# A change to a kernel

A Trainium2 kernel in raw Bass. Each change is traced through the code before it is run; then its result is given, and at the end why.

## The inputs

From the reference program:

~~~python
D_MODEL = 1024
BATCH = 1
SEQ = 512
DEPTH = 1
DEC_BATCH = 8
DEC_SEQ = 1
PAST_LEN = 4096
PAGE_SIZE = 128
MIX_WIDTH = D_MODEL
LRU_WIDTH = MIX_WIDTH // 2
LRU_HEADS = 8
LRU_HEAD_DIM = LRU_WIDTH // LRU_HEADS
CONV_WIDTH = 4
LRU_C = 8.0
MLA_WIDTH = MIX_WIDTH - LRU_WIDTH
MLA_HEADS = 8
QK_NOPE_DIM = 64
QK_ROPE_DIM = 32
QK_HEAD_DIM = QK_NOPE_DIM + QK_ROPE_DIM
V_HEAD_DIM = MLA_WIDTH // MLA_HEADS
Q_LORA_RANK = 256
KV_LORA_RANK = 128
ROPE_THETA = 10000.0
ATTN_SCALE = QK_HEAD_DIM ** -0.5
D_FF = 2816
FFN_CONV_WIDTH = 3
Q_BLOCK = 128
EPS = 1e-6
IN_COLS = 2 * LRU_WIDTH + Q_LORA_RANK + KV_LORA_RANK + QK_ROPE_DIM
IN_SPLITS = (LRU_WIDTH, 2 * LRU_WIDTH, 2 * LRU_WIDTH + Q_LORA_RANK,
             2 * LRU_WIDTH + Q_LORA_RANK + KV_LORA_RANK)
kernel_name = 'hymba_rglru_mla_convffn_adaln_step'
~~~

The reference program's inputs, by name, type and shape:

~~~text
x_prompt: float32 [1, 512, 1024]
x_sample: float32 [8, 1, 1024]
cache_kv_latent: float32 [1, 320, 128, 128]
cache_k_rope: float32 [1, 320, 128, 32]
state_lru_h: float32 [1, 8, 512]
state_lru_conv: float32 [1, 8, 3, 512]
state_ffn_conv: float32 [1, 8, 2, 5632]
page_table: int32 [8, 32]
c_prompt: float32 [1, 1024]
c_sample: float32 [8, 1024]
w_ada: float32 [1, 1024, 6144]
b_ada: float32 [1, 6144]
norm1_g: float32 [1, 1024]
w_in: float32 [1, 1024, 1440]
lru_conv_w: float32 [1, 4, 512]
lru_conv_b: float32 [1, 512]
lru_w_a: float32 [1, 8, 64, 64]
lru_b_a: float32 [1, 512]
lru_w_x: float32 [1, 8, 64, 64]
lru_b_x: float32 [1, 512]
lru_lambda: float32 [1, 512]
q_lora_norm_g: float32 [1, 256]
w_uq: float32 [1, 256, 768]
q_nope_norm_g: float32 [1, 64]
q_rope_norm_g: float32 [1, 32]
kv_lora_norm_g: float32 [1, 128]
k_rope_norm_g: float32 [1, 32]
w_ukv: float32 [1, 128, 1024]
k_nope_norm_g: float32 [1, 64]
lru_out_norm_g: float32 [1, 512]
mla_out_norm_g: float32 [1, 512]
w_o: float32 [1, 1024, 1024]
norm2_g: float32 [1, 1024]
w_up: float32 [1, 1024, 5632]
ffn_conv_w: float32 [1, 3, 5632]
ffn_conv_b: float32 [1, 5632]
w_down: float32 [1, 2816, 1024]
~~~

## The kernel

This version passes the check below. Parts that the changes do not touch are left out, as marked.

~~~python
import math
from contextlib import ExitStack
import concourse.bass as bass
from concourse import mybir
F32 = mybir.dt.float32
FR = mybir.dt.float32r
I32 = mybir.dt.int32
ALU = mybir.AluOpType
ACT = mybir.ActivationFunctionType
AX = mybir.AxisListType
RMAX = bass.bass_isa.ReduceOp.max
P = 128
D = 1024
KT = D // P
NP, NS = 512, 8
T = NP + NS
H = T // 2
LT = 4
LW = LT * P
HEADS = 8
NOPE, ROPE, VD = 64, 32, 64
QK = NOPE + ROPE
# ... lines 23 to 100 left out
        self.eng, self.sem, self.n, self.base = eng, sem, 0, 0
# ... lines 102 to 107 left out
    def seq(self, ins):
        self.need(self.did(ins))
# ... lines 110 to 138 left out
def job(n):
    return n % 4 + 4 * (USED[n % 4] + n // 4)
# ... lines 141 to 144 left out
J_NQ, J_NKV, J_QS, J_GR, J_WT, J_QST, J_QA, J_SPREAD, J_NLRU = [J_IN[name] for name in ("nq", "nkv", "qs", "gr", "wt", "qst", "qa", "spread", "nlru")]
# ... lines 146 to 152 left out
NG = 8
GT = [4] * NG
UNIT = NG + KTILES
def unit_jobs():
    order = []
    for g in range(NG):
        order.append(("t", g + 2) if g + 2 < NG else ("tn", g + 2 - NG))
        order += [("k", 4 * g + n) for n in range(GT[g])]
    assert len(order) == UNIT
    return {x: n for n, x in enumerate(order)}
UJ = unit_jobs()
def key_job(u, kind, n):
    if kind == "t" and n < 2:
        return n if u == 0 else 2 + UNIT * (u - 1) + UJ["tn", n]
    x = UJ[kind, n]
    if u == NS - 1:
        x -= (x > UJ["tn", 0]) + (x > UJ["tn", 1])
    return 2 + UNIT * u + x
KEY_JOBS = UNIT * NS
RECURRENT_AT = ((1, 2), (2, 2), (4, 0), (4, 2))
BANKS = (("qt", "ns", "mt", "mb", "s1"),
         ("kt", "s20", "s3", "p20", "pv", "nk", "p3", "p1", "mix"))
# ... lines 175 to 177 left out
def bank_jobs():
    at = [{}, {}]
    for b in range(2):
        for u in range(NS + 1):
            for name in BANKS[b]:
                if name in OF_FORMER and u > 0 or name in OF_FIRST and u == 0 or name not in OF_FORMER + OF_FIRST and u < NS:
# ... lines 184 to 193 stand in the diff
J_Y = [job(DOWN0 + KT + n) for n in (1, 2, 3, 5)]
J_YL, J_YS = job(DOWN0 + KT + 4), job(DOWN0 + KT + 6)
def up_job(n):
    return job(UP0 + n)
def build(nc, t):
    with ExitStack() as ctx:
        def sb(name, shape, dt=F32):
            return ctx.enter_context(nc.sbuf_tensor(name, shape, dt))
        def parts_at(name, shape, at):
            size = 4 * math.prod(shape[1:])
            return [nc.alloc_sbuf_tensor_at(f"{name}_{part}", shape, FR, offset=at + n * size) for n, part in enumerate(("high", "low"))]
        def sem(name):
            return ctx.enter_context(nc.semaphore(name))
# ... lines 207 to 212 left out
        hT = sb("hT", [P, KT, T])
        sq_at = -(-nc.sbuf_base // 32) * 32
        sq = sb("sq", [P, KT, T])
        rs = sb("rs", [P, T])
# ... lines 217 to 227 left out
        RW = sb("RW", [P, 12288])
# ... lines 229 to 234 left out
        ident, ones = C("ident"), C("ones")
        def pr(name, k=0, n=1, rows=(0, P)):
            return par[rows[0]:rows[1], ROWS[name] + k:ROWS[name] + k + n]
# ... lines 238 to 296 left out
        sq_all = sq[:, :, :].rearrange("p k n -> p (k n)")
        qtok = sq_all[:, 0:4 * HEADS * QK].rearrange("p (a n) -> p a n", a=4)
        headq, headk = sq_all[:, 3072:3584], sq_all[:, 3584:4096]
        qs_sq = RW[:, 12096:12288]
        query_sq = RW[:, 11328:12096]
        key_sq = [RW[:, 11328:11840], RB[:, 8336:8848]]
        lru_sq = hT[:, LT:KT, :]
# ... lines 304 to 312 left out
        hpt = nc.alloc_sbuf_tensor_at("head_probs_turned", [P, 4, NP], F32, offset=bd_at)
        hp = RW[:, 10752:10752 + 10 * P]
        recH = nc.alloc_sbuf_tensor_at("recurrent_high", [P, LT, T], FR, offset=bd_at)
        recL = nc.alloc_sbuf_tensor_at("recurrent_low", [P, LT, T], FR, offset=behind_at)
        assert 2 * LT * P + 3 * T >= LT * T and 5 * 160 + 2 * LW + 720 >= LT * T
        mxH, mxL = parts_at("mixed", [P, LT, T], rb_at)
# ... lines 319 to 324 stand in the diff
        woL1 = nc.alloc_sbuf_tensor_at("first_output_weights3", [P, KT, P], FR, offset=sq_at + 4 * 3120)
        wo_high = [woH0[:, :, :], woH1[:, :, :]] + [woH[:, m % 2, :, :] for m in range(2, KT)]
        wo_low = [woL0[:, :, :], woL1[:, :, :]] + [woL[:, m % 2, :, :] for m in range(2, KT)]
        woR = [RB[:, n:n + KT * P].rearrange("p (k n) -> p k n", k=KT) for n in (4176, 5200, 6256)]
        n_lat = ALLT * P
        n_kr = 36 * ROPE
        lat = [RW[:, e * n_lat:e * n_lat + KTILES * P].rearrange("p (c d) -> p c d", c=KTILES) for e in (1, 0)]
        kr_ = [RW[:, 2 * n_lat + e * n_kr:2 * n_lat + (e + 1) * n_kr].rearrange("p (c d) -> p c d", c=36) for e in range(2)]
# ... lines 333 to 340 left out
        wup = RW[:, 0:4096].rearrange("p (c k n) -> p c k n", c=2, k=2 * KT)
        wuH, wuL = parts_at("up_weights", [P, 2 * KT, P], rw_at + 4 * 4096)
        wdn = RW[:, 0:2 * FT * P].rearrange("p (c k n) -> p c k n", c=2, k=FT)
# ... lines 344 to 346 left out
        UU = [RW[:, 8192 + 2 * UW * e:8192 + 2 * UW * (e + 1)].rearrange("p (g n) -> p g n", g=2) for e in range(2)]
        CV = [RW[:, 8192 + 4 * UW + T * g:8192 + 4 * UW + T * (g + 1)] for g in range(2)]
        GE = RW[:, 8192 + 4 * UW + 2 * T:8192 + 4 * UW + 3 * T]
# ... lines 350 to 352 left out
        ft_tok = sq[0:4 * FT, :, :].rearrange("p k n -> p (k n)")[:, 1536:1536 + 5 * P]
        assert 2 * FT * P <= KT * T + 1536
        ps = [ctx.enter_context(nc.psum_tensor(f"ps{i}", [P, 2, 512], F32)) for i in range(4)]
        psum_full = [sem(f"psum_full{i}") for i in range(4)]
        psum_free = [sem(f"psum_free{i}") for i in range(4)]
        def halves(j, rows=(0, P)):
            return ps[j % 4][rows[0]:rows[1], :, 0:H]
        def flat(j):
            return ps[j % 4][:, :, :].rearrange("p a b -> p (a b)")
# ... lines 362 to 381 left out
        s_sq = sem("squares_done")
        s_rs = sem("rstd_done")
# ... lines 384 to 398 left out
        s_mix = sem("mixed_done")
# ... lines 400 to 418 left out
        s_pd = sem("decode_prob_sums_done")
        s_wkn = sem("key_weights_in")
        s_tailz = sem("prob_tails_cleared")
        s_krk = sem("rope_key_rows_set")
        s_msk = sem("scores_masked")
        s_sm = sem("decode_score_steps")
        s_d8 = sem("decode_residual_scaled")
        s_pads = sem("conv_pads_cleared")
        s_ut = sem("last_rows_kept")
# ... lines 428 to 434 stand in the diff
        s_smhi = sem("samples_mixed_high")
        s_smlo = sem("samples_mixed_low")
        s_wup = [sem(f"w_up_in{e}") for e in range(2)]
        s_whi = sem("mlp_weights_high")
        s_wlo = sem("mlp_weights_low")
        s_mhi = sem("mixed_high")
        s_mlo = sem("mixed_low")
# ... lines 442 to 446 left out
        s_rlo = sem("recurrent_low")
# ... lines 448 to 473 left out
        key_free = [sem(f"key_slot_free{i}") for i in range(3)]
        bank_full = [sem(f"head_bank_full{i}") for i in range(2)]
        bank_free = [sem(f"head_bank_free{i}") for i in range(2)]
        def full(eng, j, lap=0):
            eng.wait_ge(psum_full[j % 4], j // 4 + 1 + lap)
        def claim(eng, j, lap=0):
            if j // 4 >= 1 or not isinstance(lap, int):
                eng.wait_ge(psum_free[j % 4], j // 4 + lap)
        def free_value(j, lap=0):
            return j // 4 + 1 + lap
# ... lines 484 to 487 left out
        def kfull(eng, j):
            eng.wait_ge(key_full[j % 3], j // 3 + 1)
        def kfree(eng, j):
            eng.wait_ge(key_free[j % 3], j // 3 + 1)
# ... lines 492 to 495 left out
        def bfree(eng, name, u):
            eng.wait_ge(bank_free[BANK[name]], BJ[BANK[name]][name, u] + 1)
# ... lines 498 to 510 left out
        def _(sp):
# ... lines 512 to 569 left out
            for a in range(5):
                sp.wait_ge(psum_free[(J_LOUT[a]) % 4], free_value(J_LOUT[a]))
# ... lines 572 to 575 left out
            for a in range(5, 7):
                sp.wait_ge(psum_free[(J_LOUT[a]) % 4], free_value(J_LOUT[a]))
# ... lines 578 to 605 left out
            def last_rows():
                sp.wait_ge(psum_free[J_FT % 4], free_value(J_FT))
# ... lines 608 to 619 left out
            for n in range(4):
                sp.wait_ge(psum_free[J_Y[n] % 4], free_value(J_Y[n]))
                sp.dma_start(t["o_y_p"][0, P * n:P * n + P, 0:D - P], y_tok[n][:, 0:D - P]).then_inc(s_out, 16)
            sp.wait_ge(psum_free[J_YL % 4], free_value(J_YL))
            sp.dma_start(t["o_y_p"].rearrange("b (n p) d -> p (b n) d", p=P)[:, :, D - P:D], y_last).then_inc(s_out, 16)
            sp.wait_ge(psum_free[J_YS % 4], free_value(J_YS))
# ... lines 626 to 629 left out
        def _(pool):
            nc.gpsimd.memset(BD[:, :, :, :], 0.0).then_inc(s_bdz, 1)
            def add_squares(first, n, squares, added):
                for k in range(1, n):
                    pool.wait_ge(s_sq, squares + k + 1)
                    if k > 1:
                        pool.wait_ge(s_nsum, added + k - 1)
                    nc.gpsimd.tensor_tensor(sq[:, first, :], sq[:, first, :], sq[:, first + k, :], ALU.add).then_inc(s_nsum, 1)
# ... lines 638 to 647 left out
            def fetch(dst, src, rows, done):
                nc.gpsimd.indirect_dma_start(dst.rearrange("p c d -> p (c d)"), None, src, bass.IndirectOffsetOnAxis(ap=rows, axis=0)).then_inc(done, 16)
# ... lines 650 to 660 left out
            for k in range(1, LT):
                pool.wait_ge(s_sq, KT + 4 + k + 1)
                if k > 1:
                    pool.wait_ge(s_lrn, k - 1)
                nc.gpsimd.tensor_tensor(lru_sq[:, 0, :], lru_sq[:, 0, :], lru_sq[:, k, :], ALU.add).then_inc(s_lrn, 1)
            def low_latents(u, g):
                j = key_job(u, "t", g)
                pool.wait_ge(s_tT, NG * u + g + 1)
                kfree(pool, j)
                r = (NG * u + g) % 3
                nc.gpsimd.tensor_tensor(latL[:, r, :], turned[:, r, 0:4 * P], latH[:, r, :].bitcast(F32), ALU.subtract).then_inc(s_lo, 1)
            def recurrent_low(k):
                if k == 0:
# ... lines 674 to 679 stand in the diff
                nc.gpsimd.tensor_tensor(wo_low[m], woR[m], wo_high[m].bitcast(F32), ALU.subtract).then_inc(s_wflo, 1)
            pool.wait_ge(s_mix, LT)
            for g in range(2):
                low_latents(0, g)
            for u in range(NS):
                for g in range(NG):
                    if 0 < u < NS - 1 and g == 1:
                        kfull(pool, key_job(u - 1, "t", NG - 1))
                        cached_keys((u + 1) % 2, u + 1)
                    if g + 2 < NG:
                        low_latents(u, g + 2)
                    elif u < NS - 1:
# ... lines 692 to 709 stand in the diff
                        pool.wait_ge(psum_free[(up_job(2 * e + g)) % 4], free_value(up_job(2 * e + g), i))
                        nc.gpsimd.tensor_copy(UT[:, :, bass.ds(FT * g + 2 * i + e, 1)], UU[e][:, g, NP:UW].unsqueeze(2)).then_inc(s_ut, 1)
        @block.tensor
        def _(pe):
            mm = nc.tensor.matmul
            def tr(out, in_, n):
                return nc.tensor.transpose(out, in_, ident[0:n, 0:n])
            def both(j, lhsT, src, start, stop, rows=(0, P), lap=0):
                for h in range(2):
                    last = mm(ps[j % 4][rows[0]:rows[1], h, 0:H], lhsT, src[:, h * H:(h + 1) * H], start=start, stop=stop)
                return last
            def keep_busy(scratch, n):
                for _ in range(n):
                    mm(scratch, ones, cst[:, 0:2 * P], start=True, stop=True)
            spare = ps[3][:, 1, 0:2 * P]
# ... lines 725 to 728 left out
            last.then_inc(psum_full[J_C % 4], 1)
            def turn_x(k):
                j = J_XT[k]
                claim(pe, j)
# ... lines 733 to 736 left out
                tr(flat(j)[:, NP:T], xs_tok[:, P * k:P * k + P], NS).then_inc(psum_full[j % 4], 1)
            def mod_chunk(n, q, arrived):
                j = J_ROW[n]
                if q == 0:
                    claim(pe, j)
                pe.wait_ge(*arrived)
                for kk in range(2):
                    k = 2 * q + kk
                    for g in range(4):
                        last = mm(flat(j)[32 * g:32 * g + 32, 0:256], cT[:, k, :], ring[:, q if n < 2 else q % 2, kk, 256 * g:256 * g + 256],
                                  start=(k == 0), stop=(k == KT - 1))
                last.then_inc(s_ada_used if q < 3 else psum_full[j % 4], 1)
            def later_chunk(c):
                mod_chunk(2 + c // 4, c % 4, (s_ada2[c % 2], 16 * (c // 2 + 1)))
            def mod_columns(n):
                j = J_COL[n]
                claim(pe, j)
                pe.wait_ge(psum_free[J_ROW[n] % 4], free_value(J_ROW[n]))
                for m in range(2):
                    last = tr(flat(j)[:, P * m:P * m + P], rows_of(n)[:, P * m:P * m + P], P)
                last.then_inc(psum_full[j % 4], 1)
            def norm_sum(j, n, base, first=0):
                claim(pe, j)
                for k in range(n):
                    pe.wait_ge(s_sq, base + k + 1)
                    last = both(j, ones, sq[:, first + k, :], k == 0, k == n - 1)
                last.then_inc(psum_full[j % 4], 1)
            def added_sum(j, tile, nth):
                claim(pe, j)
                pe.wait_ge(s_nsum, nth)
                both(j, ones, sq[:, tile, :], True, True).then_inc(psum_full[j % 4], 1)
            def first_chunk(n, q):
                mod_chunk(n, q, (s_ada[q], 16 * (n + 1)))
            pe.wait_ge(psum_free[J_C % 4], free_value(J_C))
# ... lines 771 to 779 left out
            tr(flat(J_PAR)[:, 0:NROWS], par_rows[0:NROWS, 0, :], NROWS).then_inc(psum_full[J_PAR % 4], 1)
            claim(pe, J_FPAR)
            tr(flat(J_FPAR)[:, 0:88], par_rows[0:88, 1, :], 88)
            tr(flat(J_FPAR)[:, 88:176], par_rows[0:88, 2, :], 88).then_inc(psum_full[J_FPAR % 4], 1)
# ... lines 784 to 788 left out
            last.then_inc(psum_full[J_STATE % 4], 1)
# ... lines 790 to 792 left out
            both(J_N1, ones, sq[:, 0, :], True, True).then_inc(psum_full[J_N1 % 4], 1)
# ... lines 794 to 805 left out
            def w_in(n):
# ... lines 807 to 816 left out
                last.then_inc(psum_full[j % 4], 1)
# ... lines 818 to 825 left out
            for g in range(2):
                for k in range(LT):
# ... lines 828 to 830 left out
                    both(j, BD[:, g, k, :], XC[:, k, :], True, True).then_inc(psum_full[j % 4], 1)
# ... lines 832 to 834 left out
            mm(flat(J_GR)[:, 0:ROPE], ones[NOPE:QK, :], gdiag, start=True, stop=True).then_inc(psum_full[J_GR % 4], 1)
# ... lines 836 to 839 left out
            last.then_inc(psum_full[J_WT % 4], 1)
# ... lines 841 to 854 left out
            pe.wait_ge(s_sq, KT + 4)
            both(j, C("blk", QK, R)[:, NOPE:QK], sq[NOPE:QK, 3, :], True, True, R).then_inc(psum_full[j % 4], 1)
# ... lines 857 to 859 left out
            def queries(a):
# ... lines 861 to 866 left out
                last.then_inc(psum_full[j % 4], 1)
            def keys_and_values(a):
# ... lines 869 to 871 left out
                mm(flat(j)[:, 512:1024], kvT[:, P * a:P * a + P], wv, start=True, stop=True).then_inc(psum_full[j % 4], 1)
# ... lines 873 to 879 left out
            last.then_inc(psum_full[J_QS % 4], 1)
# ... lines 881 to 883 left out
            both(j, C("perm", QK, R)[:, NOPE:QK], krT[NOPE:QK, :], True, True, R).then_inc(psum_full[j % 4], 1)
# ... lines 885 to 903 left out
            def stored_rows(a):
# ... lines 905 to 908 left out
                mm(flat(j)[0:n, KV:KV + ROPE], krT[NOPE:QK, P * a:P * a + n], C("ident", QK, R)[:, NOPE:QK],
                   start=True, stop=True).then_inc(psum_full[j % 4], 1)
            def stored_columns(n, src, c0, w):
# ... lines 912 to 915 left out
                last.then_inc(psum_full[j % 4], 1)
# ... lines 917 to 919 left out
            pe.wait_ge(psum_free[J_WT % 4], free_value(J_WT))
            for h in range(HEADS):
                last = mm(flat(J_QA)[:, NS * h:NS * h + NS], keyT[0:NOPE, P * h:P * h + P], gq8[:, h, :], start=True, stop=True)
            last.then_inc(psum_full[J_QA % 4], 1)
            keys_and_values(3)
            claim(pe, J_SPREAD)
            mm(flat(J_SPREAD)[:, 0:NS * HEADS], C("spread", P, R), QRS[NOPE:QK, :, :], start=True, stop=True).then_inc(psum_full[J_SPREAD % 4], 1)
# ... lines 927 to 933 left out
            both(J_NLRU, ones, lru_sq[:, 0, :], True, True).then_inc(psum_full[J_NLRU % 4], 1)
# ... lines 935 to 938 left out
            def kclaim(j):
                if j < 3:
                    pe.wait_ge(psum_free[j], USED[j])
                else:
                    pe.wait_ge(key_free[j % 3], j // 3)
# ... lines 944 to 980 left out
            def head_mix(u):
# ... lines 982 to 993 left out
                last.then_inc(is_full("mix"), 1)
# ... lines 995 to 999 left out
            def new_token_keys():
                bclaim("nk", 0)
                mm(bank("nk")[0:NS, :], kvT[:, NP:T], wkn[:, :], start=True, stop=True).then_inc(is_full("nk"), 1)
# ... lines 1003 to 1006 left out
            def spread_max(u):
                bclaim("mb", u)
                pe.wait_ge(s_am, u)
                mm(bank("mb")[:, 0:HEADS], ones[0:HEADS, :], dmax, start=True, stop=True).then_inc(is_full("mb"), 1)
            def pv(u):
                e = (u - 1) % 2
                bclaim("pv", u)
                pe.wait_ge(s_pd, u)
# ... lines 1015 to 1032 left out
            def unit(u):
                e = u % 2
                pe.wait_ge(s_kwq, 2 * (u + 1))
                for g in range(NG):
# ... lines 1037 to 1041 left out
                    pe.wait_ge(s_lo, NG * u + g + 1)
# ... lines 1043 to 1085 left out
            def out_products(m, k):
                j = J_WO[m]
                for n, (w, src) in enumerate(((wo_high[m], mixed_high), (wo_high[m], mixed_low), (wo_low[m], mixed_high))):
                    last = both(j, w[:, k, :], src[k], k == 0 and n == 0, k == KT - 1 and n == 2)
                if k == KT - 1:
                    last.then_inc(psum_full[j % 4], 1)
            def out_weights(m):
                if m < 2:
                    pe.wait_ge(s_wflo, m + 1)
                else:
# ... lines 1096 to 1113 stand in the diff
            bfree(pe, "mb", NS)
# ... lines 1115 to 1143 stand in the diff
                claim(pe, J_WO[m])
                out_weights(m)
                for k in range(KT):
                    out_products(m, k)
# ... lines 1148 to 1154 stand in the diff
            keep_busy(flat(j)[:, 768:1024], 4)
            pe.wait_ge(s_fst, 16)
            for b in range(NS):
                c = 512 * (b // 4) + 4 * FT * (b % 4)
                last = tr(flat(j)[:, c:c + 4 * FT], fs_tok[:, b, :], 4 * FT)
            last.then_inc(psum_full[j % 4], 1)
            def up_products(e, g, k):
                last = three(up_job(2 * e + g), wuH, wuL, KT * g + k, hH, hL, k, k == 0, k == KT - 1)
                if k == KT - 1:
                    last.then_inc(psum_full[up_job(2 * e + g) % 4], 1)
            def up_start(e, g, i):
                claim(pe, up_job(2 * e + g), i)
# ... lines 1167 to 1187 left out
            def first_columns(first):
                pe.wait_ge(s_x2, KT - 1)
                for n in range(first, first + 2):
# ... lines 1191 to 1194 left out
                    last.then_inc(psum_full[j % 4], 1)
            for m in range(KT):
# ... lines 1197 to 1207 left out
                last.then_inc(psum_full[j % 4], 1)
                if m == 1:
# ... lines 1210 to 1213 left out
                    last.then_inc(psum_full[J_FT % 4], 1)
# ... lines 1215 to 1221 left out
            last.then_inc(psum_full[J_YL % 4], 1)
            tr(flat(J_YS)[0:NS, D - P:D], xT[:, KT - 1, NP:T], P).then_inc(psum_full[J_YS % 4], 1)
        @block.scalar
        def _(act):
            A = nc.scalar.activation
            st = Steps(act, s_act)
            epsc = small[:, 0:1]
            def rstd(j, width, rows=(0, P), lap=0, dst=None):
                full(act, j, lap)
                dst = rs[rows[0]:rows[1], :] if dst is None else dst
                A(two(dst), halves(j, rows), ACT.Ln, bias=epsc[rows[0]:rows[1], :], scale=1.0 / width).then_inc(psum_free[j % 4], 1)
                act.wait_ge(psum_free[j % 4], free_value(j, lap))
# ... lines 1234 to 1239 left out
            A(gmod[:, :, :].rearrange("p k n -> p (k n)"), flat(J_C)[:, 0:72], ACT.Tanh, scale=0.5).then_inc(s_silu, 1)
            nc.scalar.preload_act_table_set("natural_log_exp_and_others")
            for k in range(KT):
                j = J_XT[k]
                act.wait_ge(psum_free[j % 4], free_value(j))
                A(sq[:, k, :], xT[:, k, :], ACT.Square).then_inc(s_sq, 1)
# ... lines 1246 to 1250 left out
            rstd(J_N1, D).then_inc(s_rs, 1)
            in_high(0)
            act.wait_ge(s_shift, 1)
            for k in range(KT):
                act.wait_ge(s_hp, k + 1)
                A(hH[:, k, 0:NP], h1[:, k, 0:NP], ACT.Identity, bias=modT[:, k, 0:1]).then_inc(s_h, 1)
# ... lines 1257 to 1259 left out
            A(small[:, 8:12], small[:, 4:8], ACT.Exp, scale=-1.0).then_inc(s_sp, 1)
            for n in range(2, 6):
                in_high(n)
            def latent(m, dst):
# ... lines 1264 to 1267 left out
                act.wait_ge(psum_free[j % 4], free_value(j))
                A(sq[rows[0]:rows[1], m - 8, :], dst, ACT.Square).then_inc(s_sq, 1)
# ... lines 1270 to 1273 left out
            for g, dst in ((0, TA), (1, TI)):
                for k in range(LT):
                    j = J_GATE[g * LT + k]
                    full(act, j)
                    A(two(dst[:, k, :]), halves(j), ACT.Tanh, bias=small[:, 20 + 4 * g + k:21 + 4 * g + k],
                      scale=0.5).then_inc(psum_free[j % 4], 1)
            for k in range(LT):
                act.wait_ge(psum_free[(J_GATE[k]) % 4], free_value(J_GATE[k]))
# ... lines 1282 to 1287 left out
            for k in range(LT):
                A(TA[:, k, :], TA[:, k, :], ACT.Tanh, bias=small[:, 28 + k:29 + k], scale=small[:, 28 + k:29 + k]).then_inc(s_ta, 1)
# ... lines 1290 to 1292 left out
            rstd(J_NQ, QL, dst=sq[:, 0, :]).then_inc(s_rs, 1)
            latent(11, krT[NOPE:QK, :])
            in_high(9)
            rstd(J_NKV, KV, dst=sq[:, 1, :]).then_inc(s_rs, 1)
# ... lines 1297 to 1306 left out
            rstd(J_KR[0], 1, (NOPE, QK), dst=sq[NOPE:QK, 2, :]).then_inc(s_rs, 1)
            act.wait_ge(s_tiny, 2)
            A(TA[:, :, :], TA[:, :, :], ACT.Exp, scale=0.5).then_inc(s_lru, 1)
            gate_branch(1)
            in_high(11)
            def prep_squares(j, dst, w):
                full(act, j)
                A(dst[:, 0:w], flat(j)[:, 0:w], ACT.Square).then_inc(s_psq, 1)
            def prep_rstd(i, w):
# ... lines 1316 to 1318 left out
                A(r, r, ACT.Exp, scale=-0.5).then_inc(s_prs, 1)
# ... lines 1320 to 1333 left out
            def lru_squares(first):
                for k in range(first, first + 2):
                    A(lru_sq[:, k, :], GG[:, k, :], ACT.Square).then_inc(s_sq, 1)
            gate_branch(3)
            for k in range(LT):
                act.wait_ge(psum_free[J_WIN[LT + k] % 4], free_value(J_WIN[LT + k]))
# ... lines 1340 to 1348 left out
            def stored_columns(n, w):
                j = J_LOUT[5 + n]
                full(act, j)
                A(lout[0:w, n, :], flat(j)[0:w, 0:LW], ACT.Copy).then_inc(psum_free[j % 4], 1)
# ... lines 1353 to 1366 left out
            rstd(J_NLRU, LW).then_inc(s_rs, 1)
# ... lines 1368 to 1370 left out
            def rstd_keys(u):
                e = (u - 1) % 2
                act.wait_ge(s_sqr, KTILES * u)
                A(ssd[e], ssd[e], ACT.Ln, bias=epsc, scale=1.0 / NOPE).then_inc(s_act2, 1)
                act.wait_ge(s_act2, u)
                A(ssd[e], ssd[e], ACT.Exp, scale=-0.5).then_inc(s_drs, 1)
            def probs(u):
                e = (u - 1) % 2
                bfree(act, "mb", u)
                A(snd[e], snd[e], ACT.Exp, scale=SCALE).then_inc(s_dp, 1)
            def latents(u, g):
# ... lines 1382 to 1385 left out
                A(latH[:, r, :], kflat(j)[:, 0:4 * P], ACT.Copy).then_inc(key_free[j % 3], 1)
# ... lines 1387 to 1401 left out
            def mixed(u):
# ... lines 1403 to 1407 left out
                A(out[:, 1:3, :], halves_of[VD:2 * VD], ACT.Copy).then_inc(is_free("mix"), 1)
            def unit(u):
                for g in range(NG):
# ... lines 1411 to 1414 left out
                    for n in range(GT[g]):
# ... lines 1416 to 1420 left out
                        A(sqd[(KTILES * u + c) % 3].rearrange("p (h n) -> p h n", h=2), kslot(j)[:, :, 0:4 * NOPE], ACT.Square).then_inc(s_sqd, 1)
# ... lines 1422 to 1424 left out
                        A(snd[u % 2][:, HEADS * c:HEADS * c + HEADS].rearrange("p (g h) -> p g h", g=2),
                          kslot(j)[:, :, 4 * NOPE:KWW], ACT.Copy).then_inc(key_free[j % 3], 1)
# ... lines 1427 to 1436 left out
                        if (g, n) == (5, 0) and u == 0:
                            bfull(act, "nk", 0)
                            A(new_sq, bank("nk")[0:NS, :], ACT.Square).then_inc(is_free("nk"), 1)
                        if (g, n) == (6, 2) and u == 0:
                            act.wait_ge(s_new, 1)
                            A(new_rstd, new_rstd, ACT.Ln, bias=epsc[0:NS, :], scale=1.0 / NOPE).then_inc(s_new, 1)
                            act.wait_ge(s_new, 2)
                            A(new_rstd, new_rstd, ACT.Exp, scale=-0.5).then_inc(s_new, 1)
# ... lines 1445 to 1454 left out
            def recurrent_high(k):
                act.wait_ge(s_mix, LT)
                A(mixed_high[k], hT[:, k, :], ACT.Copy).then_inc(s_rhi, 1)
            def first_high(m):
                bfull(act, "pv", NS - 1)
                act.wait_ge(s_wo[m], 16)
                A(wo_high[m], woR[m], ACT.Copy).then_inc(s_wfhi, 1)
            full(act, J_LOUT[6])
            act.wait_ge(s_krk, 1)
            for g in range(2):
                latents(0, g)
# ... lines 1466 to 1499 stand in the diff
                act.wait_ge(s_wup[c], 32 * loads)
                if before is not None:
                    full(act, before, lap)
                A(wuH[:, KT * g:KT * g + KT, :], wup[:, c, KT * g:KT * g + KT, :], ACT.Copy).then_inc(s_whi, 1)
            for k in range(KT):
                if k + 4 < KT:
                    out_high(k + 4)
                act.wait_ge(s_x1, k + 1)
                A(sq[:, k, :], xT[:, k, :], ACT.Square).then_inc(s_sq, 1)
# ... lines 1509 to 1512 left out
            act.wait_ge(s_mix, 2 * LT)
            rstd(J_N2, D).then_inc(s_rs, 1)
            for k in range(KT):
                act.wait_ge(s_hp, KT + k + 1)
                A(hH[:, k, 0:NP], h2[:, k, 0:NP], ACT.Identity, bias=modT[:, 3 * KT + k, 0:1]).then_inc(s_h, 1)
# ... lines 1518 to 1563 left out
        def _(dve):
# ... lines 1565 to 1567 left out
            def copy_out(j, dst, src, ready=None):
                full(dve, j)
                V.tensor_copy(dst, src).then_inc(psum_free[j % 4], 1)
                dve.wait_ge(psum_free[j % 4], free_value(j))
# ... lines 1572 to 1591 left out
            def add_square(k):
                dve.wait_ge(s_sq, k + 1)
                if k > 1:
                    dve.wait_ge(s_n1, k - 1)
                V.tensor_tensor(sq[:, 0, :], sq[:, 0, :], sq[:, k, :], ADD).then_inc(s_n1, 1)
# ... lines 1597 to 1610 left out
            dve.wait_ge(psum_free[J_COL[0] % 4], free_value(J_COL[0]))
            V.scalar_tensor_tensor(gmod[:, :, :], modT[:, KT:2 * KT, :], 1.0,
                                   pr("norm1_g", 0, KT).unsqueeze(2).to_broadcast([P, KT, 9]), ADD, MUL).then_inc(s_gain, 1)
            dve.wait_ge(s_gain, 1)
            def scaled_input(k):
                V.scalar_tensor_tensor(h1[:, k, 0:NP], xT[:, k, 0:NP], gmod[:, k, 0:1], rs[:, 0:NP], MUL, MUL).then_inc(s_hp, 1)
# ... lines 1617 to 1622 left out
            dve.wait_ge(s_rs, 1)
# ... lines 1624 to 1634 left out
            dve.wait_ge(psum_free[J_COL[1] % 4], free_value(J_COL[1]))
# ... lines 1636 to 1664 left out
            V.tensor_scalar(small[:, 24:28], pr("lru_b_x", 0, 4), 0.5, None, MUL).then_inc(s_sp, 1)
            full(dve, J_WIN[0])
            pads = st.did(V.memset(XX[:, :, 0:3], 0.0))
            for k in range(LT):
# ... lines 1669 to 1671 left out
                dve.wait_ge(psum_free[j % 4], free_value(j))
# ... lines 1673 to 1745 left out
            def prep_queries(i, j, dst, heads, a, done):
                r = rr[(i + 1) % 2]
                dve.wait_ge(s_prs, i + 1)
                src = flat(j)[:, 0:heads * QK].rearrange("p (h d) -> p h d", d=QK)
# ... lines 1750 to 1813 left out
            for i in range(2):
                src = flat(J_QST)[0:QK, P * i:P * i + P].rearrange("p (g n) -> p g n", g=4)[:, :, 0:NS]
                V.tensor_scalar(gq8[:, i:HEADS:2, :], src[0:NOPE], qscale[0:NOPE, :], None, MUL).then_inc(s_qg, 1)
                V.tensor_copy(QRS[NOPE:QK, :, i:HEADS:2], src[NOPE:QK].rearrange("p g n -> p n g")).then_inc(s_qg, 1)
# ... lines 1818 to 1828 left out
            src = flat(J_SPREAD)[:, 0:NS * HEADS].rearrange("p (b h) -> p b h", b=NS)
# ... lines 1830 to 1834 left out
            dve.wait_ge(psum_free[J_SPREAD % 4], free_value(J_SPREAD))
# ... lines 1836 to 1839 left out
            def lru_normed():
                for k in range(LT):
                    V.scalar_tensor_tensor(hT[:, k, :], GG[:, k, :], pr("lru_out_norm_g", k), rs[:, :], MUL, MUL).then_inc(s_mix, 1)
# ... lines 1843 to 1864 left out
            def prob_sums(u):
                e = (u - 1) % 2
                dve.wait_ge(s_dp, u)
                V.tensor_reduce(pd[e], snd[e].rearrange("p (c h) -> p h c", h=HEADS), AX.X, ADD).then_inc(s_pd, 1)
# ... lines 1869 to 1963 left out
            dve.wait_ge(s_rs, 5)
# ... lines 1965 to 1968 left out
            head_max(NS)
            shift(NS)
            prob_sums(NS)
            def low_part(k):
                dve.wait_ge(s_mhi, k - LT + 1)
                V.tensor_tensor(mixed_low[k][:, 0:NP], hT[:, k, 0:NP], mixed_high[k][:, 0:NP].bitcast(F32), SUB).then_inc(s_mlo, 1)
# ... lines 1975 to 2001 stand in the diff
                b0, b1 = ps[j % 4][:, 0, 0:H], ps[j % 4][:, 1, 0:NP - H]
                V.tensor_tensor(d8[:, m, :], ps[j % 4][:, 1, NP - H:H], modT[:, gate + m, 1:9], MUL).then_inc(s_d8, 1)
                v = st.did(V.scalar_tensor_tensor(xT[:, m, 0:H], b0, g, xT[:, m, 0:H], MUL, ADD))
                V.scalar_tensor_tensor(xT[:, m, H:NP], b1, g, xT[:, m, H:NP], MUL, ADD).then_inc(psum_free[j % 4], 1)
                dve.wait_ge(s_d8, nth)
                st.need(v)
                dve.wait_ge(psum_free[j % 4], free_value(j))
# ... lines 2009 to 2013 left out
            for m in range(KT):
                residual(J_WO[m], m, 2 * KT, s_x1, m + 1)
# ... lines 2016 to 2021 left out
            st.seq(V.tensor_tensor(gmod[:, :, :], gmod[:, :, :], pr("norm2_g", 0, KT).unsqueeze(2).to_broadcast([P, KT, 9]), MUL))
            dve.wait_ge(s_rs, 7)
            def scaled(k):
                V.scalar_tensor_tensor(h2[:, k, 0:NP], xT[:, k, 0:NP], gmod[:, k, 0:1], rs[:, 0:NP], MUL, MUL).then_inc(s_hp, 1)
# ... lines 2026 to 2030 left out
            st.seq(V.tensor_tensor(dec, xT[:, :, NP:T], rs[:, NP:T].unsqueeze(1).to_broadcast([P, KT, NS]), MUL))
# ... lines 2032 to 2041 left out
            for h in range(2):
                ins = V.tensor_copy(FS[:, :, NS * h:NS * h + NS].rearrange("p m n -> p n m"),
                                    ps[J_FST % 4][:, h, 0:2 * FT * NS].rearrange("p (n m) -> p n m", n=NS))
                st.did(ins) if h == 0 else ins.then_inc(psum_free[J_FST % 4], 1)
            dve.wait_ge(psum_free[J_FST % 4], free_value(J_FST))
# ... lines 2047 to 2054 left out
            def mlp(i, e, left):
# ... lines 2056 to 2060 left out
                for g in range(2):
                    j = up_job(2 * e + g)
                    dve.wait_ge(psum_free[j % 4], free_value(j, i))
# ... lines 2064 to 2129 left out
~~~

## The check

Each version is built for the chip and then run in the instruction-level simulator with its race detector on. The run must end, and the outputs must be finite and agree with the reference within bounds. A version can fail by a data race, a semaphore race, a deadlock, NaN or inf, wrong values, a read of memory that it has not written, or a refusal by the build. The simulator fills memory that was never written with NaN and refuses most reads of bytes that still belong to an earlier tile.

## Change 1, to the kernel above

~~~diff
--- before.py
+++ after.py
@@ -184,10 +184,10 @@
                     at[b][name, u] = len(at[b])
     return at
 BJ = bank_jobs()
-J_VP, J_NMLA = job(3), job(7)
-J_WO = [job(n) for n in (0, 1, 2, 11, 4, 5, 6, 8)]
-J_N2, J_FST = job(9), job(10)
-UP0 = KT + 4
+J_VP, J_NMLA, J_NMP = job(3), job(7), job(2)
+J_WO = [job(n) for n in (0, 1, 6, 11, 4, 5, 10, 8)]
+J_N2, J_FST = job(9), job(12)
+UP0 = KT + 5
 DOWN0 = UP0 + 2 * FT
 J_FT = job(DOWN0 + 2)
 J_DOWN = [job(DOWN0 + m + (m >= 2)) for m in range(KT)]
@@ -319,6 +319,7 @@
         mixed_high = [recH[:, k, :] for k in range(LT)] + [mxH[:, k, :] for k in range(LT)]
         mixed_low = [recL[:, k, :] for k in range(LT)] + [mxL[:, k, :] for k in range(LT)]
         hpt_last = sq[:, 0:4, 0:NP]
+        mix_sum, mix_sq, mix_last = sq_all[:, 2304:2304 + NP], RW[:, 8960:8960 + NP], RW[:, 8448:8448 + NP]
         woH, woL = parts_at("output_weights", [P, 2, KT, P], rw_at + 4 * 8192)
         first_at = [rw_at + 4 * n for n in (4224, 5248, 6272)]
         woH0, woH1, woL0 = [nc.alloc_sbuf_tensor_at(f"first_output_weights{n}", [P, KT, P], FR, offset=at) for n, at in enumerate(first_at)]
@@ -428,7 +429,7 @@
         s_qbd = sem("decode_rope_queries_done")
         s_x1 = sem("x1_done")
         s_msum = sem("mixed_squares_added")
-        s_mch = sem("mixed_squares_summed")
+        s_msq = sem("last_mixed_squares_done")
         s_ssq = sem("samples_mixed_squares_done")
         s_srs = sem("samples_mixed_rstd_done")
         s_smix = sem("samples_mixed_done")
@@ -674,6 +675,17 @@
                     pool.wait_ge(s_out, 16 * 10)
                 pool.wait_ge(s_rhi, k + 1)
                 nc.gpsimd.tensor_tensor(mixed_low[k], hT[:, k, :], mixed_high[k].bitcast(F32), ALU.subtract).then_inc(s_rlo, 1)
+            def mixed_squares(n):
+                if n == 0:
+                    bfree(pool, "mix", NS - 3)
+                    kfull(pool, key_job(NS - 2, "t", NG - 1))
+                else:
+                    pool.wait_ge(s_msum, n)
+                if n in (2, 4):
+                    nc.gpsimd.tensor_tensor(mix_sum, mix_sum, mix_sq, ALU.add).then_inc(s_msum, 1)
+                else:
+                    k, to = ((0, mix_sum), (1, mix_sq), None, (2, mix_sq))[n]
+                    nc.gpsimd.tensor_tensor(to, hT[:, LT + k, 0:NP], hT[:, LT + k, 0:NP], ALU.mult).then_inc(s_msum, 1)
             def first_low(m):
                 bfull(pool, "pv", NS - 1)
                 pool.wait_ge(s_wfhi, m + 1)
@@ -692,18 +704,17 @@
                         low_latents(u + 1, g + 2 - NG)
                     if u == NS - 1 and 2 <= g < 2 + LT:
                         recurrent_low(g - 2)
+                    if u == NS - 1 and g < 5:
+                        mixed_squares(g)
                     if u == NS - 1 and g >= NG - 2:
                         first_low(g + 2 - NG)
                     if 0 < u < NS - 1 and g == 3:
                         bfull(pool, "pv", u)
                         cached_latents((u + 1) % 2, u + 1)
-            pool.wait_ge(s_pd, NS)
-            for k in range(1, LT):
-                pool.wait_ge(s_sq, KT + 8 + k + 1)
-                if k > 1:
-                    pool.wait_ge(s_msum, k - 1)
-                nc.gpsimd.tensor_tensor(sq[:, 0, 0:NP], sq[:, 0, 0:NP], sq[:, k, 0:NP], ALU.add).then_inc(s_msum, 1)
-            add_squares(0, KT - 1, KT + 12, 0)
+            pool.wait_ge(s_msq, 1)
+            pool.wait_ge(s_msum, 5)
+            nc.gpsimd.tensor_tensor(mix_sum, mix_sum, mix_last, ALU.add).then_inc(s_msum, 1)
+            add_squares(0, KT - 1, KT + 9, 0)
             with pool.Fori(0, FT // 2) as i:
                 for e in range(2):
                     for g in range(2):
@@ -1096,18 +1107,26 @@
                     pe.wait_ge(s_wolo, m - 1)
             def recurrent_part(m, ks):
                 if ks[0] == 0:
-                    if m < 3:
+                    if m < 2:
                         pe.wait_ge(key_free[m], (KEY_JOBS - m + 2) // 3)
                     claim(pe, J_WO[m])
                     out_weights(m)
                 for k in ks:
                     pe.wait_ge(s_rlo, k + 1)
                     out_products(m, k)
+            def half_products(m, k, h):
+                j = J_WO[m]
+                for n, (w, src) in enumerate(((wo_high[m], mixed_high), (wo_high[m], mixed_low), (wo_low[m], mixed_high))):
+                    mm(ps[j % 4][:, h, 0:H], w[:, k, :], src[k][:, H * h:H * h + H], start=(k == 0 and n == 0), stop=(k == KT - 1 and n == 2))
             recurrent_part(0, range(LT))
             recurrent_part(1, (0,))
             turn_max(NS)
             recurrent_part(1, (1,))
             spread_max(NS)
+            pe.wait_ge(key_free[2], (KEY_JOBS - 2 + 2) // 3)
+            claim(pe, J_NMP)
+            pe.wait_ge(s_msum, 6)
+            mm(ps[J_NMP % 4][:, 0, :], ones, mix_sum, start=True, stop=True).then_inc(psum_full[J_NMP % 4], 1)
             recurrent_part(1, (2, 3))
             pv(NS)
             recurrent_part(2, (0,))
@@ -1115,29 +1134,37 @@
             bfree(pe, "pv", NS)
             j = J_VP
             claim(pe, j)
+            pe.wait_ge(s_rlo, 2)
             for n in range(NS):
                 last = mm(flat(j)[:, HEADS * n:HEADS * n + HEADS], OLR[:, n, :], C("pick", HEADS), start=True, stop=True)
+                if n == 3:
+                    half_products(2, 1, 0)
             last.then_inc(s_olr, 1)
-            recurrent_part(2, (1,))
-            pe.wait_ge(s_msum, LT - 1)
-            mm(ps[j % 4][:, 1, :], ones, sq[:, 0, 0:NP], start=True, stop=True).then_inc(s_mch, 1)
+            half_products(2, 1, 1)
+            recurrent_part(2, (2,))
             pe.wait_ge(s_ol, 1)
             for h in range(HEADS):
                 last = mm(flat(j)[VD * (h % 2):VD * (h % 2) + VD, 64 + NS * (h // 2):64 + NS * (h // 2) + NS], wv[:, h, :], OL[:, :, h], start=True, stop=True)
             last.then_inc(psum_full[j % 4], 1)
-            recurrent_part(2, (2, 3))
+            recurrent_part(2, (3,))
             claim(pe, J_NMLA)
             pe.wait_ge(s_ssq, 1)
             for k in range(LT):
                 last = mm(flat(J_NMLA)[:, 0:NS], ones, sq[:, k, NP:T], start=(k == 0), stop=(k == LT - 1))
             last.then_inc(psum_full[J_NMLA % 4], 1)
+            for k in range(LT, LT + 2):
+                pe.wait_ge(s_mlo, k - LT + 1)
+                half_products(0, k, 0)
             recurrent_part(3, range(LT))
             for k in range(LT, KT):
                 pe.wait_ge(s_mlo, k - LT + 1)
                 if k == LT:
                     pe.wait_ge(s_smlo, 1)
                 for m in range(3):
-                    out_products(m, k)
+                    if m == 0 and k < LT + 2:
+                        half_products(m, k, 1)
+                    else:
+                        out_products(m, k)
             for k in range(LT, KT):
                 out_products(3, k)
             for m in range(4, KT):
@@ -1148,7 +1175,7 @@
             claim(pe, J_N2)
             pe.wait_ge(s_nsum, KT - 2)
             both(J_N2, ones, sq[:, 0, :], True, False)
-            pe.wait_ge(s_sq, 2 * KT + 12)
+            pe.wait_ge(s_sq, 2 * KT + 9)
             both(J_N2, ones, sq[:, KT - 1, :], False, True).then_inc(psum_full[J_N2 % 4], 1)
             j = J_FST
             claim(pe, j)
@@ -1466,34 +1493,33 @@
             for u in range(NS):
                 unit(u)
             rstd_keys(NS)
-            for k in range(LT):
-                A(sq[:, k, 0:NP], hT[:, LT + k, 0:NP], ACT.Square).then_inc(s_sq, 1)
+            A(mix_last, hT[:, KT - 1, 0:NP], ACT.Square).then_inc(s_msq, 1)
             probs(NS)
             def out_high(m):
                 act.wait_ge(s_wo[m % 3], 16 * (m // 3 + 1))
                 if m >= 4:
                     full(act, J_WO[m - 2])
                 A(wo_high[m], woR[m % 3], ACT.Copy).then_inc(s_wohi, 1)
+            full(act, J_NMP)
+            rsp = rs[:, 0:NP]
+            A(rsp, ps[J_NMP % 4][:, 0, :], ACT.Ln, bias=epsc, scale=1.0 / LW).then_inc(psum_free[J_NMP % 4], 1)
+            act.wait_ge(psum_free[J_NMP % 4], free_value(J_NMP))
+            A(rsp, rsp, ACT.Exp, scale=-0.5).then_inc(s_rs, 1)
             out_high(2)
-            out_high(3)
-            act.wait_ge(s_mch, 1)
-            rsp = rs[:, 0:NP]
-            st.seq(A(rsp, ps[J_VP % 4][:, 1, :], ACT.Ln, bias=epsc, scale=1.0 / LW))
-            A(rsp, rsp, ACT.Exp, scale=-0.5).then_inc(s_rs, 1)
-            act.wait_ge(psum_free[J_VP % 4], free_value(J_VP))
-            A(sq[:, 0:LT, NP:T], hT[:, LT:KT, NP:T], ACT.Square).then_inc(s_ssq, 1)
             def mixed_part(k):
                 act.wait_ge(s_mix, k + 1)
                 A(mixed_high[k][:, 0:NP], hT[:, k, 0:NP], ACT.Copy).then_inc(s_mhi, 1)
             act.wait_ge(s_mix, LT)
             mixed_part(LT)
-            mixed_part(LT + 1)
+            out_high(3)
+            for k in range(LT + 1, KT):
+                mixed_part(k)
+            act.wait_ge(psum_free[J_VP % 4], free_value(J_VP))
+            A(sq[:, 0:LT, NP:T], hT[:, LT:KT, NP:T], ACT.Square).then_inc(s_ssq, 1)
             full(act, J_NMLA)
             A(rs[:, NP:T], flat(J_NMLA)[:, 0:NS], ACT.Ln, bias=epsc, scale=1.0 / LW).then_inc(psum_free[J_NMLA % 4], 1)
             act.wait_ge(psum_free[J_NMLA % 4], free_value(J_NMLA))
             A(rs[:, NP:T], rs[:, NP:T], ACT.Exp, scale=-0.5).then_inc(s_srs, 1)
-            mixed_part(LT + 2)
-            mixed_part(LT + 3)
             act.wait_ge(s_smix, 1)
             A(mxH[:, :, NP:T], hT[:, LT:KT, NP:T], ACT.Copy).then_inc(s_smhi, 1)
             def up_high(c, g, loads, before=None, lap=0):
@@ -1975,27 +2001,32 @@
             def out_low(m):
                 dve.wait_ge(s_wohi, m - 1)
                 V.tensor_tensor(wo_low[m], woR[m % 3], wo_high[m].bitcast(F32), SUB).then_inc(s_wolo, 1)
+            def normed_mix(k):
+                V.scalar_tensor_tensor(hT[:, LT + k, 0:NP], hT[:, LT + k, 0:NP], pr("mla_out_norm_g", k), rs[:, 0:NP], MUL, MUL).then_inc(s_mix, 1)
+            dve.wait_ge(s_rs, 6)
+            normed_mix(0)
             out_low(2)
             finish(NS)
+            normed_mix(1)
+            normed_mix(2)
+            normed_mix(3)
+            low_part(LT)
             dve.wait_ge(s_olr, 1)
             bfree(dve, "pv", NS)
             V.tensor_tensor(OL[:, :, :].rearrange("p b h -> p (b h)"), flat(J_VP)[:, 0:NS * HEADS],
                             DEN[:, :, :].rearrange("p b h -> p (b h)"), MUL).then_inc(s_ol, 1)
+            low_part(LT + 1)
             full(dve, J_VP)
             V.tensor_copy(hT[:, LT:KT, NP:T], flat(J_VP)[:, 64:64 + LT * NS].rearrange("p (k n) -> p k n", n=NS)).then_inc(psum_free[J_VP % 4], 1)
             out_low(3)
-            dve.wait_ge(s_rs, 6)
-            for k in range(LT):
-                V.scalar_tensor_tensor(hT[:, LT + k, 0:NP], hT[:, LT + k, 0:NP], pr("mla_out_norm_g", k), rs[:, 0:NP], MUL, MUL).then_inc(s_mix, 1)
-                if k > 0:
-                    low_part(LT + k - 1)
             hs = hT[:, LT:KT, NP:T]
             dve.wait_ge(s_srs, 1)
             st.seq(V.tensor_tensor(hs, hs, rs[:, NP:T].unsqueeze(1).to_broadcast([P, LT, NS]), MUL))
             V.tensor_tensor(hs, hs, pr("mla_out_norm_g", 0, LT).unsqueeze(2).to_broadcast([P, LT, NS]), MUL).then_inc(s_smix, 1)
-            low_part(KT - 1)
+            low_part(KT - 2)
             dve.wait_ge(s_smhi, 1)
             V.tensor_tensor(mxL[:, :, NP:T], hs, mxH[:, :, NP:T].bitcast(F32), SUB).then_inc(s_smlo, 1)
+            low_part(KT - 1)
             def residual(j, m, gate, done, nth):
                 g = modT[:, gate + m, 0:1]
                 full(dve, j)
~~~

### Trace

1. The hunks in order.
   - Job table: J_NMP = job(2), J_WO = jobs 0,1,6,11,4,5,10,8, J_FST = job(12), UP0 = KT + 5.
   - New views: `mix_sum` = sq_all 2304:2816, `mix_sq` = RW 8960:9472, `mix_last` = RW 8448:8960.
   - `s_mch` gives way to `s_msq`.
   - Pool: `mixed_squares(n)` in the last unit for g 0..4. The tail loses its wait on `s_pd` and its loop on `s_sq`, gains one add, and `add_squares` has base KT + 9.
   - PE: the key_free[2] wait moves, J_NMP appears, half products go on J_WO[2] and J_WO[0], and the N2 wait becomes 2 * KT + 9.
   - ACT: four squares on `s_sq` become one on `s_msq`. The rstd reads J_NMP, and `mixed_part` calls move up.
   - DVE: `normed_mix` and the first two `low_part` calls move up.

2. PSUM jobs by tensor.
   - ps[0]: WO0 (0), WO4 (4), WO7 (8), FST (12).
   - ps[1]: WO1 (1), WO5 (5), N2 (9).
   - ps[2]: NMP (2), WO2 (6), WO6 (10).
   - ps[3]: VP (3), NMLA (7), WO3 (11).
   - Jobs 0..12 appear once each and UP0 = 13 follows. PE issues each column in that order, and `claim` and `full` derive their counts from the job number. The table is consistent.

3. NMP against the key slots. `recurrent_part` now waits on key_free for m < 2 only. The third wait is printed as `pe.wait_ge(key_free[2], (KEY_JOBS - 2 + 2) // 3)` ahead of `claim(pe, J_NMP)`, the same formula at m = 2. J_WO[2] then claims at USED[2] + 1, which the ACT Ln on J_NMP supplies. That closes the slot handover.

4. `mixed_squares`, count by count.
   - n = 0 writes `mix_sum` (s_msum 1).
   - n = 1 waits 1 and writes `mix_sq` (2).
   - n = 2 waits 2 and adds (3).
   - n = 3 waits 3 and rewrites `mix_sq` with k = 2 (4).
   - n = 4 waits 4 and adds (5).
   - The tail waits s_msq 1 and s_msum 5, adds `mix_last` (6), and PE waits 6.
   - Each product has two SBUF inputs and an SBUF output, legal on Pool. The chain orders its own steps across the Q7 cores too. Count 6 is reachable.

5. Bytes of the three views. `first_at` at 4224 suggests n_lat = 4224, so kr_[0] starts at 8448 and both RW views lie in kr_[0], the buffer of even units. `kfull(pool, key_job(NS - 2, "t", NG - 1))` is the condition `cached_keys` uses before refilling that parity. `mix_last` is written by ACT after the last unit. `woH[:, 0]` covers RW 8192:9216, but `out_high(2)` runs after `full(act, J_NMP)`, hence after s_msum 6 and both Pool reads. `mix_sum` starts above the 2072 columns of `hpt_last` and ends before `woL1` at 3120. Other tenants of sq columns 2304:2816 are in left-out lines.

6. Does `bfree(pool, "mix", NS - 3)` cover hT tiles LT..LT+2? The tail issues no mix for NS, so mix runs once in each of units 0..7. With two heads of 64 rows per tile, heads 0..5 fill three tiles and unit 5 is the last needed. The mapping inside `mixed` is left out; nothing printed contradicts this.

7. Half products. `half_products(2, 1, 0)` follows k = 0, and half 1 follows after the VP loop. Each half is its own bank, and start is true only at k = 0, n = 0. The PSUM page of the Trainium skill says a first matmul clears bits over the bank in the quadrants it writes. The VP products that start inside the loop are in ps[3], so the sums in ps[2] survive. For J_WO[0], k = 4 and 5 do columns 0:260 first, which contain no sample column, and then half 1 after `s_smlo`. k = 6 and 7 use `out_products`, which increments `psum_full` once. The sums are complete.

8. Wait cycle around the mix norm? ACT runs `probs(NS)`, Ln and Exp on NMP (s_rs 6), `out_high(2)`, then `mixed_part(4)`. DVE waits s_rs 6, runs `normed_mix(0)`, then `out_low(2)` on s_wohi 1. PE continues with J_WO[2] on s_wolo 1. DVE's `low_part(4)` needs s_mhi 1 and `low_part(5)` needs s_mhi 2; ACT reaches both before its wait on VP free, given s_mix 8 from the three `normed_mix` calls. s_ssq, NMLA, s_srs, s_smix, s_smhi and s_smlo then follow in turn. No cycle appears here.

9. Is `mxH` free when `mixed_part(LT)` writes it? It lies in RB from column 0, and the write may now precede `finish(NS)`. RB's tenants there are left out, so the printed lines do not decide it.

10. Count `s_sq`, whose increments the diff changes.
    - The passing version has KT = 8 input squares, 4 latents (PE waits `KT + 4`), 4 lru squares (Pool waits up to KT + 4 + 3 + 1 = 16), 4 mix squares (`KT + 8 + k + 1`, up to 20), and 8 x1 squares up to 28. PE's old wait 2 * KT + 12 = 28 is that total.
    - The diff removes `A(sq[:, k, 0:NP], ... ).then_inc(s_sq, 1)` over LT trips, four increments. Its replacement ends in `.then_inc(s_msq, 1)`, and no added line increments `s_sq`.
    - The count before x1 is therefore 16, and x1 square k brings it to 17 + k: 17 at k = 0, 21 at k = 4, 24 at k = 7.

11. The new waits drop by three instead of four. `add_squares(0, KT - 1, KT + 9, 0)` waits 17 + k + 1: k = 1 waits 19 (one square late), k = 6 waits 24, reached with square 7. Pool finishes and s_nsum reaches 6. PE then issues the first N2 product and meets `pe.wait_ge(s_sq, 2 * KT + 9)`, which is 25. The total is 24.

12. Could a left-out increment supply the 25th? Left-out lines are the same in both versions. An extra increment ahead of x1 square 7 would have made the old 28 pass before that square was written, an unordered read of sq[:, 7] in the passing version. After the x1 squares ACT goes to `rstd(J_N2, D)`, whose `full` waits for the very product PE withholds. DVE waits `s_rs` 7, which that rstd supplies. PE, ACT and DVE then stand still.

13. Forecast. The hang at N2 follows on every schedule from printed counts. The RB overlap of step 9 and the sq tenancy of step 5 are only possible faults. The moved PSUM jobs and accumulation halves close. The expected outcome is a deadlock, with PE waiting for s_sq 25 against a final 24.

Verdict before the run: it deadlocks (chance of passing: 4 in 100).

### Result

The version deadlocked.

~~~text
DeadlockException: Deadlock detected!
simulate(): machine quiescent with 62 timeline(s) still parked — deadlock:
  core 0 I-10577: parked on SemWait { wait: SyncWait { sync_type: semaphore, id: 136, ant_name: Some("rstd_done"), wait_mode: sem_ge_imm, wait_value: Some(7), wait_reg: None }, receive_overhead_ns: 7 }
  core 0 I-11103: parked on SemWait { wait: SyncWait { sync_type: semaphore, id: 199, ant_name: Some("mlp_weights_low"), wait_mode: sem_ge_reg, wait_value: None, wait_reg: Some("SP_tmp_206") }, receive_overhead_ns: 0 }
  core 0 I-11106: parked on SemWait { wait: SyncWait { sync_type: semaphore, id: 105, ant_name: Some("psum_free1"), wait_mode: sem_ge_reg, wait_value: None, wait_reg: Some("Pool_tmp_633") }, receive_overhead_ns: 8 }
[cut]
~~~

## Trying a fix

Steps 10 to 12 found this fault. The wait on `rstd_done` for 7 is DVE's; it needs the N2 rstd, which PE withholds at `s_sq` 25 against a total of 24. Both bases must drop by four, Pool's `KT + 9` too. The message is cut.

~~~diff
--- before.py
+++ after.py
@@ -715,5 +715,5 @@
             pool.wait_ge(s_msum, 5)
             nc.gpsimd.tensor_tensor(mix_sum, mix_sum, mix_last, ALU.add).then_inc(s_msum, 1)
-            add_squares(0, KT - 1, KT + 9, 0)
+            add_squares(0, KT - 1, KT + 8, 0)
             with pool.Fori(0, FT // 2) as i:
                 for e in range(2):
@@ -1176,5 +1176,5 @@
             pe.wait_ge(s_nsum, KT - 2)
             both(J_N2, ones, sq[:, 0, :], True, False)
-            pe.wait_ge(s_sq, 2 * KT + 9)
+            pe.wait_ge(s_sq, 2 * KT + 8)
             both(J_N2, ones, sq[:, KT - 1, :], False, True).then_inc(psum_full[J_N2 % 4], 1)
             j = J_FST
~~~

Pool now waits 18 to 23 for k = 1 to 6, each reached exactly with x1 square k, and PE waits 24, reached with square 7. Neither wait can pass before its square. The run came as far as `s_rs` 7, so the earlier handovers complete. The remaining risk is a fault after N2, where the up and down jobs have shifted by one, or a byte overlap of steps 5 and 9 that is reported late. Chance of passing: 88 in 100.

The patched version passed the check.

The run confirms both counts in the simulator; the patched version was not run on a chip. The patch cures the fault and gives up no overlap of the change. "Both bases must drop by four" is false for Pool: its old waits ended at 24, which the x1 squares reach, so `KT + 9` was one square late but harmless. The edit to `KT + 8` was tested only together with PE's, so it is not proven alone.

## Why change 1 failed

The deciding rule comes from the code: a wait above the final count of a semaphore that is only incremented never passes. In the earlier kernel `pe.wait_ge(s_sq, 2 * KT + 12)` asked for 28, exactly the total of 8 + 4 + 4 + 4 + 8, and that equality protected the N2 product. A chip would hang too, since the Trainium skill's page on debugging hangs lists unsatisfiable semaphore waits as a cause.

The trace in hindsight. The forecast was right. Steps 10 and 11 decided it, and step 12 excluded a hidden increment and followed the block to the wait that the message shows. Their counts hold. Step 5 is wrong in one sentence: not all other tenants of sq columns 2304:2816 are in left-out lines, since the printed `qtok` covers sq_all columns 0:3072 and the printed x1 squares write tiles 4 and 5; this does not touch the forecast. The Pool wait on `psum_free1` agrees with step 11's "Pool finishes".

Steps 5, 6 and 9 rested partly on left-out lines: the uses of the other tenants of the sq columns, the mapping inside `mixed`, and the tenants of RB under `mxH`. The patched version keeps all three places unchanged and passed with the race detector on, which settles those doubts for the simulator. On a chip they are not run. The pass likewise supports the job table and split accumulations of steps 2, 3 and 7.

To carry over. When a change moves increments off a semaphore, recount its final value and every later absolute wait. Subtract the increments removed, and add back a replacement only if it goes to that same semaphore.
